# A change to a kernel

A Trainium2 kernel in raw Bass. Each change is traced through the code before it is run; then its result is given, and at the end why.

## The inputs

From the reference program:

~~~python
D_MODEL = 1024
BATCH = 1
SEQ = 512
DEPTH = 2
D_MIX = D_MODEL
CHUNK = 128
A_GROUPS = 4
A_WIDTH = D_MIX // 4
A_HEAD = A_WIDTH // A_GROUPS
B_GROUPS = 4
B_WIDTH = D_MIX // 4
CONV_W = 3
C_HEADS = 4
C_WIDTH = D_MIX // 2
C_HEAD = C_WIDTH // C_HEADS
ROPE_BASE = 10000.0
D_PROJ = 2 * A_WIDTH + 3 * B_WIDTH + 4 * C_WIDTH
D_FF = 2816
MACARON = 0.5
EPS = 1e-6
N_EVEN = (DEPTH + 1) // 2
N_ODD = DEPTH // 2
POOL_DIM = D_MODEL // 2
POOL_WINDOWS = (2, 4, 8, 16)
N_POOL_GROUPS = len(POOL_WINDOWS)
POOL_GROUP_DIM = POOL_DIM // N_POOL_GROUPS
MLA_HEADS = 8
QK_NOPE_DIM = 64
QK_ROPE_DIM = 32
QK_DIM = QK_NOPE_DIM + QK_ROPE_DIM
V_HEAD_DIM = 64
Q_LORA_RANK = 256
KV_LORA_RANK = 128
Q_BLOCK = 128
EVEN_IN_DIM = POOL_DIM + Q_LORA_RANK + KV_LORA_RANK + QK_ROPE_DIM
EVEN_MIX_DIM = POOL_DIM + MLA_HEADS * V_HEAD_DIM
LRU_WIDTH = D_MODEL
LRU_HEADS = 4
LRU_HEAD_DIM = LRU_WIDTH // LRU_HEADS
CONV_WIDTH = 4
LRU_C = 8.0
MEM_TOKENS = 256
MEM_HEADS = 4
RMS_EPS = 1e-6
def setup_inputs(seed=0):
    out = dict(first_inputs(seed))
    for name, value in second_inputs(seed + 1).items():
        if name != "x":
            out[name + "_2"] = value
    return out
def setup_inputs(seed=0):
    import zlib
    import numpy as np
    out = dict(_drawn_inputs(seed))
    spreads = {}
    factors = {'ev_norm_2': 4.138,
     'ev_pool_scale_2': 4.693,
     'ev_q_norm_2': 8.0,
     'ev_kv_norm_2': 8.0,
     'od_norm_2': 4.72,
     'od_b_rgate_2': 8.0,
     'od_b_igate_2': 8.0,
     'xa_norm_x_2': 8.0,
     'xa_norm_mem_2': 8.0,
     'ffn_norm_2': 3.138,
     'final_norm_2': 2.792}
    for name, (base, spread) in spreads.items():
        noise = np.random.default_rng([zlib.crc32(name.encode()), seed]).standard_normal(out[name].shape)
        drawn = base * np.exp(spread * noise) if base else spread * noise
        out[name] = __import__('jax').numpy.asarray(drawn.astype(out[name].dtype))
    for name, factor in factors.items():
        out[name] = (out[name] * factor).astype(out[name].dtype)
    return out
~~~

## The kernel

This version passes the check below. Parts that the changes do not touch are left out, as marked.

~~~python
from contextlib import ExitStack
import numpy as np
import concourse.bass as bass
from concourse import mybir
F32 = mybir.dt.float32
F32R = mybir.dt.float32r
I32 = mybir.dt.int32
ALU = mybir.AluOpType
ACT = mybir.ActivationFunctionType
AX = mybir.AxisListType
P = 128
SEQ = 512
D = 1024
# ... lines 14 to 22 left out
MEM = 256
NEG = -1e30
Y_ORDER = (2, 0, 1, 4, 5, 3, 6, 7)
ALL_Y = tuple(range(KD))
C_HEADS = 4
MLA_HEADS = 8
NOPE = 64
ROPE = 32
QK = NOPE + ROPE
XH = 4
LRU_HEADS = 4
LRU_C = 8.0
X_UNITS = [(kind, n, j) for pair in range(2) for kind, per in (("xq", 2), ("xk", 2), ("xv", 4))
           for n in (range(2 * pair, 2 * pair + 2) if per == 2 else (pair,)) for j in range(per)]
X_EARLY = 3
M3_UNITS = [("m3x", t) for t in range(5)] + [("m3w", 0), ("m3x", 5), ("m3x", 6), ("m3w", 1), ("m3x", 7), ("m3w", 2),
                                              ("m3g", 0), ("m3g", 1), ("m3w", 3)] + [("m3g", t) for t in range(2, 8)]
M1_UNITS = (0, 1, 2, 3, 20, 21, 22, 5, 6, 7, 23, 9, 10, 11, 24, 13, 14, 15, 25, 17, 18, 19)
F_STAGE = (0, 2, 3, 5, 8, 11)
M1_STAGE = (1, 4)
M2_STAGE = 6
XA_STAGE = (7, 10)
M3_STAGE = 9
IN_PARTS = (1, 2, 3, 4, 5, 8, 11)
# ... lines 47 to 53 stand in the diff
    if i in F_STAGE:
        return [U["down", F_STAGE.index(i), 2, m] for m in range(KD)]
    if i in M1_STAGE:
        return [U["o1", M1_STAGE.index(i), m] for m in range(KD)]
    if i in XA_STAGE:
        return [U["xo", XA_STAGE.index(i), m] for m in range(KD)]
    return [U["o3", m] for m in range(KD)]
def column_plan():
    layer = {}
    at = 0
    for name, n in (("ffn1", 8), ("mix", 8), ("ffn2", 8), ("next", 8), ("next_too", 8), ("vnorm", 2), ("conv", 6),
                    ("gn", 4)):
        layer[name] = at
        at += n
    layer["all"] = at
    rest = {}
    at = 0
    for name, n in (("first", 8), ("final1", 8), ("qn", 2), ("kvn", 1), ("pool", 4), ("od", 8),
                    ("cw", 32), ("cb", 8), ("br", 8), ("bi", 8), ("lam", 8), ("xax", 16), ("xam", 16),
                    ("ffn", 16), ("final2", 8), ("freq", 1), ("sign", 1)):
        rest[name] = at
        at += n
    rest["all"] = at
    return layer, rest
LCOL, RCOL = column_plan()
def unit_order():
    out = []
    def ffn(f):
        for c in range(3):
            for m in range(*F_RUNS[c]):
                out.extend([("gate", f, m), ("up", f, m)])
# ... lines 85 to 104 left out
    ffn(5)
    return {key: n for n, key in enumerate(out)}
U = unit_order()
NU = len(U)
BY_VECTOR = {U["gate", 0, 0], U["up", 0, 0], U["gate", 0, 1]} | {U[key] for key in M3_UNITS[2:]} | {
    U[kind, a, n, j] for kind, n, j in X_UNITS for a in range(2) if kind != "xq"}
def sevens(f):
    out = []
    for c in range(3):
        out += [("tile", m) for m in range(max(F_RUNS[c][0], PLAIN[f]), F_RUNS[c][1])]
        if c < 2:
            out += [("down", c, j) for j in range(KD // 2)]
    return out
SEQS = [sevens(f) for f in range(6)]
def rows(f, s):
    item = SEQS[f][s]
    if item[0] == "tile":
        return U["up", f, item[1]], U["gate", f, item[1]]
    return U["down", f, item[1], 2 * item[2]], U["down", f, item[1], 2 * item[2] + 1]
def block_tiles(f, s):
    item = SEQS[f][s]
    return KD // 2 if item[0] == "tile" else (F_PARTS[item[1]][1] - F_PARTS[item[1]][0]) // 2
# ... lines 127 to 133 stand in the diff
        return ("seven", f, s, 7 if row == 2 else 2)
    return ("used", u)
SQUARES_IN_BANK = tuple(i for i in range(11) if i != M2_STAGE)
BEHIND = {residual_units(i)[0] + m: ("gx" if i in SQUARES_IN_BANK else "acc", i, m - 3) for i in range(12) if i != M2_STAGE
          for m in range(X_EARLY + 1, KD if i == F_STAGE[5] else KD + 2)}
def low_part(u):
    return ("lo_by_vector" if u in BY_VECTOR else "lo", u)
SHARED = {
    "f_vector": "s13 s13_lo s2 s4 s24_lo c1 c22 turned_parts turned_lo part_sum turned_h",
    "f_scalar": "s13_hi s24_hi snap1 snap5 snap6 gained turned_hi hh turned_h_hi turned_h_hi_first",
    "f_pool": "silu_scaled hidden turned_h_lo turned_h_lo_first part_pool",
    "m1_vector": "ga ws rot_table gsum gsq centred diagonal col_rstd vsum vbias z0 ginv vn hinv ret_n ret_g y1h y1 rot_c rot_s rot_in rope gg sm "
                 "sg ret qx state rsq_lo gbias gm cg cg2 z cv cvR cy",
    "m1_scalar": "gelu csq groot hroot vtok ktok silu1 rsq rsq_hi",
    "m1_tensor": "hvar vdone kturn kv1 score1 inner gturn gmix",
    "m2_vector": "acc2 angle rope_table Rn c rk rk_s rk_c rk_turned cadd kv_rstd cn q_rstd latent pads pooled ub win "
                 "knope_odd pool_in pool_lo rot_a rot_b rot_q x_scaled",
    "m2_scalar": "sq2 sin Rn_root csq2 kvroot qroot ch pooled_hi knope V pool_hi qnope",
    "m2_tensor": "fsum kvsum qsum kv_up q_up pool_up",
    "attend_vector": "mask2 mx2_raw mx2 recip2 pn2 y2",
    "attend_scalar": "exp2 pt2 y2h",
    "attend_tensor": "score2 turn2 pv2",
# ... lines 156 to 177 left out
    def at(self, name, *event):
        return self.handle(SEMAPHORE.get(name, name)), self.known[(name, *event)] if self.known else 1
class Memory:
# ... lines 181 to 202 left out
        self.bank = [ctx.enter_context(nc.psum_tensor(f"bank{n}", [P, 512], F32)) for n in range(4)]
        self.banks56, self.banks47 = (ctx.enter_context(nc.psum_tensor(name, [P, 1024], F32)) for name in ("banks56", "banks47"))
# ... lines 205 to 264 left out
    def memory_tiles(self, a):
        outer = self.stack
        with ExitStack() as st:
# ... lines 268 to 275 left out
            out |= self.group(f"xa{a}", [
                ("pr0", NB * MEM, F32), ("pr1", NB * MEM, F32), ("pth", 2 * SEQ, F32R), ("ptl", 2 * SEQ, F32R),
                ("Rm", MEM, F32), ("mx0", NB, F32), ("mx1", NB, F32), ("sums0", NB, F32), ("sums1", NB, F32),
                ("rows", 4 * NB, F32)])
# ... lines 280 to 299 left out
def hidden_tile(M, T, m):
    if m >= PAIRED:
        k = m - PAIRED
# ... lines 303 to 310 left out
def hidden_cols(m):
    return HALF if m < PAIRED and m % 2 == 0 else SEQ
# ... lines 313 to 326 left out
    name, at = {6: ("xax", 0), 7: ("ffn", 0), 8: ("od", 0), 9: ("xax", 8), 10: ("ffn", 8), 11: ("final2", 0)}[i]
    return lambda m: M.rc(name, at + m)
CHUNK_DECAY = [(1.0 - 2.0 ** (-5 - h)) ** P for h in range(C_HEADS)]
ROW_AT = [P * i * (i + 1) // 2 for i in range(NB + 1)]
WIDE = [(i + 1) * P for i in range(NB)]
# ... lines 332 to 341 left out
def score_part(bank, i, a=0, b=None):
    at = SCORE_AT[i][1]
    return bank[SCORE_AT[i][0]][:, at + a:at + (WIDE[i] if b is None else b)]
def tensor_program(pe, S, M):
    bank = M.bank
# ... lines 347 to 358 left out
        hi, lo = M.whi[u % SLOTS], M.wlo[u % SLOTS]
# ... lines 360 to 372 left out
        hi, lo = M.whi[u % SLOTS], M.wlo[u % SLOTS]
# ... lines 374 to 393 left out
        lo = M.wlo[U[key] % SLOTS]
# ... lines 395 to 402 left out
        hi, lo = M.whi[u % SLOTS], M.wlo[u % SLOTS]
# ... lines 404 to 414 left out
    def norm(i):
        if i in IN_PARTS:
            b = claim(7, "root", i)
# ... lines 418 to 423 left out
        total(("root", i), M.acc[:, :]).then_inc(*S.tick("sum", i))
# ... lines 425 to 456 left out
        hi, lo = M.whi[u % SLOTS], M.wlo[u % SLOTS]
# ... lines 458 to 475 left out
    def ffn(f):
# ... lines 477 to 481 left out
        def plain(m):
            project(("gate", f, m), next_bank("silu", f, m)[:, :], i if m == 0 else None)
            b = next_bank("t", f, m)
            high(("up", f, m), b[:, :])
            if m == 0:
                norm(i)
            low(("up", f, m), b[:, :])
# ... lines 489 to 501 left out
        def operands(s):
            item = SEQS[f][s]
# ... lines 504 to 511 left out
        def pairs_of(c):
            return range(F_PARTS[c][0] // 2, F_PARTS[c][1] // 2)
        def fourth(s):
            x, u = bank[BANK["x7", f, s]], rows(f, s)[1]
# ... lines 516 to 518 left out
        def sixth(s, x, arrive=None):
            pe.wait_ge(*S.at("s24_hi", f, s))
            pe.wait_ge(*S.at("snap1", f, s))
            product(6, s, (seq(T[f"sh{s % 2}"], 1), seq(T[f"sl{s % 2}"], 1)), ("s24_lo", f, s), x[:, 0:HALF], False, arrive)
        def seven(s):
            item, (u1, u2) = SEQS[f][s], rows(f, s)
# ... lines 525 to 527 left out
            if item[0] == "tile":
                x_read, y_read = ("silu", f, item[1]), ("t", f, item[1])
                if s == 0:
                    arrive[5] = [("turned_lo", f, k) for k in range(4)]
            else:
                x_read, y_read = ("part_sum", f, item[1], 2 * item[2] + 1), ("part_sum", f, item[1], 2 * item[2])
                if item[2] == 0:
                    ps = pairs_of(item[1])
                    arrive = {1: [("hidden", f, 2 * p) for p in ps], 5: [("turned_h_lo_first", f, p) for p in ps],
                              2: [("hidden", f, 2 * p + 1) for p in ps], 6: [("turned_h_lo", f, p) for p in ps]}
# ... lines 538 to 541 left out
            pe.wait_ge(*S.at("s13_hi", f, s))
            product(5, s, (seq(M.whi[second], 0), seq(M.wlo[second], 0)), ("s13_lo", f, s), y[:, HALF:], True, arrive.get(5))
# ... lines 544 to 551 left out
            product(3, s, (seq(sh, 2), seq(sl, 2)), ("s24_lo", f, s), y[:, HALF:], False)
            pe.wait_ge(*S.at("snap6", f, s))
            product(7, s, (seq(M.whi[second], 1), seq(M.wlo[second], 1)), ("s13_lo", f, s), x[:, 0:HALF], False)
        if f == 0:
            a, b = next_bank("silu", 0, 0), next_bank("t", 0, 0)
            high(("gate", 0, 0), a[:, :], [("gx", i - 1, k) for k in range(KD)])
            high(("up", 0, 0), b[:, :])
            low(("gate", 0, 0), a[:, :])
            low(("up", 0, 0), b[:, :])
            norm(i)
        for m in range(0 if f else 1, PLAIN[f]):
            plain(m)
        for s in range(len(SEQS[f])):
            seven(s)
        ks = range(*F_PARTS[2])
        pairs, arrive = [hidden_tile(M, T, k) for k in ks], [("hidden", f, k) for k in ks]
        banks = []
        for m in range(X_EARLY):
            banks.append(next_bank("xs", i, m))
            part(("down", f, 2, m), banks[m][:, :], pairs, range(0, 6), True, False, arrive if m == 0 else None)
            if m == 0:
                fourth(len(SEQS[f]) - 1)
# ... lines 574 to 679 left out
    def mixer2():
# ... lines 681 to 686 left out
        sums = claim(6, "Rn_root")
        pe.matmul(sums[:, :], M.ones[:, :], M.R[:, :], start=True, stop=False)
        pe.matmul(sums[:, :], M.epsilons[:, :], M.acc[:, :], start=False, stop=True).then_inc(*S.tick("fsum"))
# ... lines 690 to 762 left out
        def begin(m):
            b = claim(BANK["xs", M2_STAGE, m], "xs", M2_STAGE, m)
            part(("o2", m), b[:, :], pairs, (0, 1, 4, 5, 2), True, False, arrive if m == 0 else None)
# ... lines 766 to 804 left out
        begin(0)
        turn(6, (2,))
        begin(1)
        turn(7)
        pool(3)
        begin(2)
# ... lines 811 to 818 left out
    def memory(a):
        i, T = XA_STAGE[a], M.xa[a]
        mp = [(seq(T["mh"], k, MEM), seq(T["ml"], k, MEM)) for k in range(KD)]
        def token_norm():
            b = claim(7, "root", i)
# ... lines 824 to 935 left out
        def begin(m):
            banks.append(next_bank("xs", i, m))
            part(("xo", a, m), banks[m][:, :], pairs, range(0, 4), True, False, arrive if m == 0 else None)
        begin(0)
        begin(1)
        attend(2)
        turn(3)
        begin(2)
# ... lines 944 to 1013 left out
def scalar_program(act, S, M, T_in):
    bank = M.bank
    def split_hi(u):
        if u >= NU:
            return
        r = u % SLOTS
        act.wait_ge(*S.at(f"loaded{r}", u))
        if u >= SLOTS:
            act.wait_ge(*S.at(*freed(u - SLOTS)))
        act.activation(M.whi[r][:, :], M.raw[r][:, :], ACT.Copy).then_inc(*S.tick("hi", u))
    def ahead(key):
        split_hi(U[key] + AHEAD)
    def root(i):
        act.wait_ge(*S.at("sum", i))
        act.wait_ge(*(S.at("rstd", i - 1) if i else S.at("acc", -1, KD - 1)))
        act.activation(M.sd[:, :], bank[7][:, :], ACT.Sqrt, bias=EPS, scale=1.0 / D).then_inc(*S.tick("root", i))
    def take_gain(f, p):
        if p:
            act.wait_ge(*S.at("turned_parts", f, p - 1))
        act.activation(bank[4][:, 0:HALF], of_half(M.x, 1, 2 * p), ACT.Copy,
                       scale=gain_after(M, F_STAGE[f] - 1)(2 * p)).then_inc(*S.tick("gained", f, p))
    def turn_hi(f, p):
        act.wait_ge(*S.at("turned_parts", f, p))
        for n in range(2):
            act.activation(seq(M.f[f]["th"], 2 * p + n), bank[5 + n][:, :], ACT.Copy, scale=-1.0 if n else 1.0).then_inc(
                *S.tick("turned_hi", f, p))
    def residual(i, keys):
        per, gain = len(keys) // KD, gain_after(M, i)
        if i == M3_STAGE - 1:
            act.wait_ge(*S.at("hidden", 4, KF - 1))
            act.dma_start(M.m3["pos"][:, :], T_in["pos"]).then_inc(*S.tick("pos3", by=16))
        if i == M2_STAGE - 1:
            act.wait_ge(*S.at("hidden", 3, KF - 1))
            act.dma_start(M.m2["rsin"][:, :].bitcast(I32), T_in["pos"]).then_inc(*S.tick("pos2", by=16))
        for m in range(KD):
# ... lines 1049 to 1051 left out
            if i == M3_STAGE - 1 and m == 2:
                act.wait_ge(*S.at("lam", "ready"))
                act.activation(M.m3["lt"][:, 0:8], M.m3["lt"][:, 0:8], ACT.Exp, scale=-1.0).then_inc(*S.tick("lam_exp"))
# ... lines 1055 to 1062 left out
            if i == F_STAGE[5] and m == KD - 1:
                for t in range(2):
                    act.activation(seq(M.x, t), seq(M.x, t), ACT.Copy, scale=M.rc("final2", t)).then_inc(*S.tick("xgain", t))
# ... lines 1066 to 1069 left out
            if i < F_STAGE[5]:
                act.activation(seq(M.gxh, m), seq(M.x, m), ACT.Copy, scale=gain(m)).then_inc(*S.tick("gxh", i, m))
# ... lines 1072 to 1074 left out
            if i == M2_STAGE - 1:
                act.wait_ge(*S.at("acc2", m - 1))
                act.activation(M.sd[:, :], seq(M.x, m), ACT.Square, scale=M.rc("final1", m)).then_inc(*S.tick("sq2", m))
# ... lines 1078 to 1081 left out
    def fresh():
# ... lines 1083 to 1085 left out
        for m in range(KD):
            act.wait_ge(*S.at(f"x_tile{m}"))
            act.activation(seq(M.gxh, m), seq(M.x, m), ACT.Copy, scale=M.rc("first", m)).then_inc(
                *S.tick("gxh_act", m))
            if m == 1:
                split_hi(0)
        split_hi(1)
# ... lines 1093 to 1096 left out
    def ffn(f):
        i, T = F_STAGE[f], M.f[f]
        def silu(m):
            act.wait_ge(*S.at("a", f, m))
            if m:
                act.wait_ge(*S.at("t", f, m - 1))
            act.activation(T["s"][:, :], x_bank(bank, f, m)[:, :], ACT.Silu).then_inc(*S.tick("silu", f, m))
        def hidden_hi(m):
            act.wait_ge(*S.at("t", f, m))
            if m % 2 == 0 and 0 < m < PLAIN[f] - 1:
                act.wait_ge(*S.at("used", U["up", f, PLAIN[f] - 1]))
            act.activation(hidden_tile(M, T, m)[0], T["u"][:, m % 2 * SEQ:m % 2 * SEQ + hidden_cols(m)], ACT.Copy).then_inc(
                *S.tick("hh", f, m))
        def turned_hidden_hi(m):
            p = m // 2
            hi = turned_tile(T, p)[0]
            if m == F_PARTS[0][1]:
                return
            if m % 2 == 0 or m - 1 == F_PARTS[0][1]:
                act.wait_ge(*S.at("turned_h", f, p, 0))
                act.activation(hi[:, 0:HALF], M.xsd[:, 0:HALF], ACT.Copy).then_inc(*S.tick("turned_h_hi_first", f, p))
            if m % 2 == 0:
                return
            act.wait_ge(*S.at("turned_h", f, p))
            act.activation(hi[:, HALF:], M.xsd[:, HALF:], ACT.Copy).then_inc(*S.tick("turned_h_hi", f, p))
        def s13_hi(s):
            u = rows(f, s)[1]
            cols = block_tiles(f, s) * P
            act.wait_ge(*S.at("s2", f, s))
            act.wait_ge(*S.at(*freed(u - SLOTS)))
            act.activation(both(M.whi[u % SLOTS][:, :], cols), both(M.banks47[:, :], cols), ACT.Copy).then_inc(
                *S.tick("s13_hi", f, s))
        def s24_hi(s):
            cols = block_tiles(f, s) * P
            act.wait_ge(*S.at("s4", f, s))
            act.wait_ge(*(S.at("seven", f, s - 2, 3) if s >= 2 else S.at("turned_lo", f, 3)))
            act.activation(both(T[f"sh{s % 2}"][:, SEQ:], cols), both(M.banks56[:, :], cols), ACT.Copy).then_inc(
                *S.tick("s24_hi", f, s))
        def m22_hi(s):
            u = rows(f, s)[1]
            act.wait_ge(*S.at(f"loaded{u % SLOTS}", u))
            act.wait_ge(*(S.at("seven", f, s - 2, 4) if s >= 2 else S.at("turned_lo", f, 3)))
            act.activation(seq(T[f"sh{s % 2}"], 0), seq(M.raw[u % SLOTS], 1), ACT.Copy).then_inc(*S.tick("hi", u))
        def snap(n, s):
            item = SEQS[f][s]
            src = bank[BANK["y7", f, s]][:, HALF:] if n == 5 else bank[BANK["x7", f, s]][:, 0:HALF]
            out = M.acc[:, 0:HALF] if n == 5 else of_half(M.sq, n // 6)
            scale = 1.0 if item[0] == "tile" else -F_SCALE[f] if n == 5 else F_SCALE[f]
            act.wait_ge(*S.at("seven", f, s, n))
            if s:
                before = SEQS[f][s - 1]
                if before[0] == "tile":
                    act.wait_ge(*S.at("c22" if n == 5 else "c1", f, s - 1))
# ... lines 1150 to 1155 stand in the diff
            split_hi(U["down", f, 2, 0] if after is None else rows(f, after)[0])
            if turned_late(f, s - 1):
                turned_hidden_hi(turned_late(f, s - 1))
            snap(1, s)
            if SEQS[f][s][0] == "down":
                snap(5, s)
            if after is None:
                split_hi(U["down", f, 2, 1])
            else:
                s13_hi(after)
            if SEQS[f][s][0] == "tile":
                snap(5, s)
            if after is not None:
                s24_hi(after)
                m22_hi(after)
            if before[0] == "tile":
                silu(before[1])
            snap(6, s)
            if before[0] == "tile":
# ... lines 1175 to 1193 stand in the diff
            ahead(("gate", f, 0))
            root(i)
            ahead(("up", f, 0))
            take_gain(0, 0)
            for p in range(4):
                turn_hi(0, p)
                if p < 3:
                    take_gain(0, p + 1)
                if p % 2 == 0:
                    silu(p // 2)
                    ahead(("gate", f, p // 2 + 1))
                else:
                    hidden_hi(p // 2)
# ... lines 1207 to 1213 stand in the diff
        ahead(("down", f, 2, 1))
        hidden_hi(KF - 1)
        residual(i, [None, None] + [("down", f, 2, m) for m in range(2, KD)])
    def mixer1(l):
        i, T = M1_STAGE[l], M.m1[l]
        act.wait_ge(*S.at("gx", i - 1, KD - 1))
        for t, src in ((T["ct"], T_in["cos"]), (T["sn"], T_in["sin"]), (T["dk"], T_in["decay"]),
                       (T["ws"], T_in["ws"][l]), (T["bs"], T_in["bs"][l])):
            act.dma_start(t[:, :], src).then_inc(*S.tick("tables", l, by=16))
        ahead(("m1v", l, 0))
        ahead(("m1v", l, 1))
        root(i)
        ahead(("m1v", l, 2))
        ahead(("m1v", l, 3))
        ahead(("m1", l, 0))
        for n in range(NB):
            act.wait_ge(*S.at("vbias", l, n))
            for h in range(C_HEADS):
                act.activation(seq(T["vtok"], n * C_HEADS + h, P), seq(bank[BANK["vtok", l, n]], h, P), ACT.Identity,
                               bias=T["vcols"][:, 6 * NB + n * C_HEADS + h:6 * NB + n * C_HEADS + h + 1],
                               scale=T["vcols"][:, NB + n:NB + n + 1]).then_inc(*S.tick("vtok", l, n))
        ahead(("m1", l, 1))
# ... lines 1236 to 1247 left out
        act.activation(T["gcols"][:, 4 * NB:], T["gcols"][:, 4 * NB:], ACT.Sqrt, bias=EPS, scale=1.0 / 64).then_inc(
# ... lines 1249 to 1251 left out
        def head_root(h):
# ... lines 1253 to 1255 left out
            act.activation(T["inv"][:, :], bank[6 if h == C_HEADS - 1 else 4][:, :], ACT.Sqrt, bias=EPS,
                           scale=1.0 / P).then_inc(*S.tick("hroot", l, h))
        for h in range(C_HEADS):
# ... lines 1259 to 1268 left out
            act.activation(T["ktok"][:, :], bank[6][:, 0:3 * P], ACT.Copy, scale=T["dk"][:, 8 * P + h:8 * P + h + 1]).then_inc(
# ... lines 1270 to 1285 left out
    def mixer2():
# ... lines 1287 to 1292 left out
        act.activation(M.sq[:, :], bank[6][:, :], ACT.Sqrt, bias=EPS * EPS, scale=1.0 / D).then_inc(*S.tick("Rn_root"))
        root(M2_STAGE)
# ... lines 1295 to 1302 left out
        act.activation(seq(T["Q"], 0), bank[7][:, :], ACT.Sqrt, bias=EPS, scale=1.0 / P).then_inc(*S.tick("kvroot"))
# ... lines 1304 to 1307 left out
        act.activation(seq(T["Q"], 1), bank[7][:, :], ACT.Sqrt, bias=EPS, scale=0.5 / P).then_inc(*S.tick("qroot"))
# ... lines 1309 to 1324 left out
        def pool_hi(j):
            act.wait_ge(*(S.at("pool_up", j) if j < 3 else S.at("used", U[("poolw",)])))
            act.activation(seq(T["yh"], j), bank[p_bank(j)][:, :], ACT.Copy, scale=M.rc("pool", j)).then_inc(
# ... lines 1328 to 1330 left out
        for half in range(2):
# ... lines 1332 to 1334 left out
            for e in range(4):
                h, b, rows = half * 4 + e, bank[q_bank(half, 2 + e // 2)], slice(e % 2 * 64, e % 2 * 64 + 64)
                if e % 2 == 0:
                    act.wait_ge(*S.at("q_up", half, 2) if e == 0 else S.at("used", U[("qup", half)]))
                act.activation(T["Q"][0:64, h * SEQ:(h + 1) * SEQ], b[rows, :], ACT.Copy).then_inc(
                    *S.tick("qnope", half, e))
        scale = QK ** -0.5
        def exponential(h, i):
            n = h % 2
            act.wait_ge(*S.at("mx2", h, i // 3))
            act.activation(T[f"pr{n}"][:, ROW_AT[i]:ROW_AT[i] + WIDE[i]], score_part(bank, i), ACT.Exp,
                           bias=T[f"mx{n}"][:, i:i + 1], scale=scale, accum_out=T[f"sums{n}"][:, i:i + 1]).then_inc(
# ... lines 1347 to 1391 left out
    def memory(a):
# ... lines 1393 to 1413 left out
        def exponentials(h):
# ... lines 1415 to 1418 left out
            for s in range(2):
                act.wait_ge(*S.at("mx3", a, h, s))
                for e in range(2):
                    n = 2 * s + e
                    act.activation(seq(T[f"pr{x}"], n, MEM), seq(bank[4 + s], e, MEM), ACT.Exp,
                                   bias=T[f"mx{x}"][:, n:n + 1], scale=T["rows"][:, 2 * NB + n:2 * NB + n + 1],
                                   accum_out=T[f"sums{x}"][:, n:n + 1]).then_inc(*S.tick("exp3", a, h, n))
        def normalise(h):
            act.wait_ge(*S.at("recip3", a, h))
            for n in range(NB):
                rows = seq(T[f"pr{h % 2}"], n, MEM)
                act.activation(rows, rows, ACT.Copy, scale=T[f"sums{h % 2}"][:, n:n + 1]).then_inc(
# ... lines 1431 to 1444 left out
        act.activation(T["Rm"][:, :], bank[6][:, 0:MEM], ACT.Sqrt, bias=EPS, scale=1.0 / D).then_inc(*S.tick("mroot", a))
# ... lines 1446 to 1448 left out
        act.activation(T["rows"][:, 0:NB], bank[7][:, 0:NB], ACT.Sqrt, bias=EPS, scale=1.0 / D).then_inc(*S.tick("root", i))
# ... lines 1450 to 1510 left out
    def mixer3():
        T = M.m3
        def first_tap(t):
            act.wait_ge(*S.at("xp", t))
            act.wait_ge(*S.at("xp0", t % 2))
            act.activation(seq(T["xc"], t), T[f"xp{t % 2}"][:, 1:1 + SEQ], ACT.Identity, bias=M.rc("cb", t),
                           scale=M.rc("cw", t)).then_inc(*S.tick("cv3_first", t))
# ... lines 1518 to 1533 left out
        def decays(h):
# ... lines 1535 to 1538 left out
            act.activation(T["aa"][:, :], T["rr"][:, :], ACT.Exp, scale=-1.0).then_inc(*S.tick("decayed", h))
# ... lines 1540 to 1553 left out
        root(M3_STAGE)
# ... lines 1555 to 1628 left out
    for half in range(2):
# ... lines 1630 to 1636 left out
        act.activation(M.sd[:, n], bank[(7, 4)[half]][:, n], ACT.Sqrt, bias=EPS, scale=1.0 / D).then_inc(
# ... lines 1638 to 1652 left out
def bank_plan():
    ring, out = Ring(), {}
    def ffn(f):
        for m in range(PLAIN[f]):
            out["a", f, m], out["u", f, m] = ring.many(2)
        for s in range(len(SEQS[f])):
# ... lines 1659 to 1710 left out
def x_bank(bank, f, m):
    return bank[BANK["a", f, m] if m < PLAIN[f] else BANK["x7", f, SEQS[f].index(("tile", m))]]
def y_bank(bank, f, m):
    return bank[BANK["u", f, m] if m < PLAIN[f] else BANK["y7", f, SEQS[f].index(("tile", m))]]
# ... lines 1715 to 1720 left out
def vector_program(dve, S, M):
    bank = M.bank
    def at_bank(*key):
        return bank[BANK[key]]
    def rstd(i):
        dve.wait_ge(*S.at("root", i))
# ... lines 1727 to 1824 left out
        hi, lo = ([seq(M.f[f][name], 2 * p + n) for n in range(2)] for name in ("th", "tl"))
# ... lines 1826 to 1829 left out
    def residual(i, last, scale):
# ... lines 1831 to 1834 left out
        if i == M2_STAGE - 1:
            dve.wait_ge(*S.at("hidden", 3, KF - 1))
            dve.memset(M.R[:, :], 0.0).then_inc(*S.tick("acc2", -1))
        for m in range(KD - 1 if i == F_STAGE[5] else KD):
# ... lines 1839 to 1858 left out
            dve.scalar_tensor_tensor(seq(M.x, m), at_bank("xs", i, m)[:, :], scale, seq(M.x, m), ALU.mult,
# ... lines 1860 to 1888 left out
    def fresh():
# ... lines 1890 to 1894 left out
        unit_lo(("gate", 0, 0))
        unit_lo(("up", 0, 0))
# ... lines 1897 to 1902 left out
        unit_lo(("gate", 0, 1))
    def ffn(f):
        i, T = F_STAGE[f], M.f[f]
        def sums(s):
            u1, u2 = rows(f, s)
            cols, at = block_tiles(f, s) * P, u2 % SLOTS * UNIT
            m11, m12, m21 = (M.raw[u % SLOTS][:, n * SEQ:n * SEQ + cols] for u, n in ((u1, 0), (u1, 1), (u2, 0)))
            for u in (u1, u2):
                dve.wait_ge(*S.at(f"loaded{u % SLOTS}", u))
            dve.wait_ge(*(S.at("s13_lo", f, s - 1) if s else S.at("turned_lo", f, 3)))
            dve.tensor_tensor(both(M.banks47[:, :], cols), both(M.raws[:, at + SEQ:at + 3 * SEQ], cols),
                              m21[:, None, :].to_broadcast([P, 2, cols]), ALU.add).then_inc(*S.tick("s13", f, s))
            dve.wait_ge(*S.at("s13", f, s))
            if s:
                dve.wait_ge(*S.at("s24_lo", f, s - 1))
            dve.tensor_tensor(bank[5][:, 0:cols], bank[4][:, 0:cols], m11, ALU.add).then_inc(*S.tick("s2", f, s))
            dve.wait_ge(*S.at("s2", f, s))
            dve.tensor_tensor(bank[6][:, 0:cols], bank[5][:, 0:cols], m12, ALU.add).then_inc(*S.tick("s4", f, s))
        def s13_lo(s):
            r, cols = rows(f, s)[1] % SLOTS, block_tiles(f, s) * P
            dve.wait_ge(*S.at("s13_hi", f, s))
            dve.tensor_tensor(both(M.wlo[r][:, :], cols), both(M.banks47[:, :], cols),
                              both(M.whi[r][:, :].bitcast(F32), cols), ALU.subtract).then_inc(*S.tick("s13_lo", f, s))
        def s24_lo(s):
            cols = block_tiles(f, s) * P
            dve.wait_ge(*S.at("s24_hi", f, s))
            dve.tensor_tensor(both(T[f"sl{s % 2}"][:, SEQ:], cols), both(M.banks56[:, :], cols),
                              both(T[f"sh{s % 2}"][:, SEQ:].bitcast(F32), cols), ALU.subtract).then_inc(*S.tick("s24_lo", f, s))
        def c22(s):
            item, x = SEQS[f][s], at_bank("x7", f, s)
# ... lines 1933 to 1941 left out
        def second_row(s):
            _, c, j = SEQS[f][s]
# ... lines 1944 to 1950 left out
        def first_row(s):
            item, y = SEQS[f][s], at_bank("y7", f, s)
            dve.wait_ge(*S.at("seven", f, s, 3))
            if item[0] == "tile":
                dve.wait_ge(*S.at("snap6", f, s))
                dve.tensor_tensor(y[:, :], y[:, :], M.sq[:, :], ALU.add).then_inc(*S.tick("c1", f, s))
                return
            m = 2 * item[2]
            dve.wait_ge(*S.at("part_pool", f, item[1], m))
            dve.scalar_tensor_tensor(seq(M.x, m), y[:, :], F_SCALE[f], seq(M.x, m), ALU.mult, ALU.add).then_inc(
                *S.tick("part_sum", f, item[1], m))
        def gate(m):
            if m < PLAIN[f]:
                dve.wait_ge(*used("gate", f, m))
            else:
                s = SEQS[f].index(("tile", m))
                dve.wait_ge(*S.at("seven", f, s, 4))
                dve.wait_ge(*S.at("c22", f, s))
            if m == 0:
                dve.wait_ge(*S.at("rstd", i))
            x = x_bank(bank, f, m)
            dve.scalar_tensor_tensor(x[:, :], x[:, :], 1.0 if m < PLAIN[f] else -1.0, M.R[:, :],
                                     ALU.mult, ALU.mult).then_inc(*S.tick("a", f, m))
        def hidden(m):
            u = seq(T["u"], m % 2)
            if m < PLAIN[f]:
                dve.wait_ge(*used("up", f, m))
            else:
                dve.wait_ge(*S.at("c1", f, SEQS[f].index(("tile", m))))
            dve.wait_ge(*S.at("silu_scaled", f, m))
            if m > 1:
                dve.wait_ge(*S.at("hidden", f, m - 2))
                if m - 2 < PAIRED:
                    dve.wait_ge(*S.at("turned_h", f, m // 2 - 1))
            dve.tensor_tensor(u, y_bank(bank, f, m)[:, :], T["s"][:, :], ALU.mult).then_inc(*S.tick("t", f, m))
        def turn_hidden(m):
            p, parts = m // 2, [seq(M.xsd, n, HALF) for n in range(4)]
            dve.wait_ge(*S.at("t", f, m))
            h11, h12, h21, h22 = (seq(T["u"], n, HALF) for n in range(4))
            if m % 2 == 0:
                if p:
                    dve.wait_ge(*S.at("turned_h_lo", f, p - 1))
                dve.tensor_tensor(parts[0], h11, h12, ALU.subtract).then_inc(*S.tick("turned_h", f, p, 0))
                return
            dve.wait_ge(*S.at("turned_h", f, p, 0))
            dve.scalar_tensor_tensor(parts[2], h22, -1.0, parts[0], ALU.mult, ALU.subtract).then_inc(
                *S.tick("turned_h", f, p, 2))
            dve.tensor_tensor(parts[1], h22, h12, ALU.subtract).then_inc(*S.tick("turned_h", f, p, 1))
            dve.wait_ge(*S.at("turned_h", f, p, 2))
            dve.scalar_tensor_tensor(parts[3], parts[2], -1.0, h21, ALU.mult, ALU.subtract).then_inc(*S.tick("turned_h", f, p))
        def begin(late):
            sums(0)
            s13_lo(0)
            hidden(late)
            turn_hidden(late)
            s24_lo(0)
        def step(s):
            after = s + 1 < len(SEQS[f])
            before = SEQS[f][s - 1] if s else ("tile", PLAIN[f] - 1)
            if s:
                c22(s - 1)
            if turned_late(f, s - 1):
                turn_hidden(turned_late(f, s - 1))
            if after:
                sums(s + 1)
                s13_lo(s + 1)
            if before[0] == "tile":
                gate(before[1])
            else:
                second_row(s - 1)
            if after:
                s24_lo(s + 1)
            if before[0] == "tile":
                hidden(before[1])
                if before[1] < PAIRED and turned_late(f, s) != before[1]:
                    turn_hidden(before[1])
# ... lines 2027 to 2033 stand in the diff
                turn_parts(0, p)
                if p % 2 == 0:
                    gate(p // 2)
                else:
# ... lines 2038 to 2046 stand in the diff
        hidden(KF - 1)
        residual(i, lambda m: ("down", f, 2, m), F_SCALE[f])
    def mixer1(l):
        i, T = M1_STAGE[l], M.m1[l]
        def split(src, tile):
            dve.tensor_scalar(seq(T["yh"], tile), src, 1.0, None, ALU.mult).then_inc(*S.tick("y1h", l, tile))
            dve.wait_ge(*S.at("y1h", l, tile))
            dve.tensor_tensor(seq(T["yl"], tile), src, seq(T["yh"], tile).bitcast(F32), ALU.subtract).then_inc(
                *S.tick("y1", l, tile))
        def gate_groups(rows):
            return rows.rearrange("p (g d) -> p g d", d=64)
        def gate_cols(n, at):
            return T["gcols"][:, at + 2 * NB * n:at + 2 * NB * (n + 1)]
        def centre(n):
            turned = gate_groups(bank[6 + n][:, :])
            dve.wait_ge(*S.at("gturn", l, n))
            dve.reduce_sum(gate_cols(n, 0), turned, AX.X).then_inc(*S.tick("gsum", l, n))
            dve.wait_ge(*S.at("gsum", l, n))
            dve.scalar_tensor_tensor(turned, gate_cols(n, 0)[:, :, None].to_broadcast([P, 2 * NB, 64]), -1.0 / 64, turned,
                                     ALU.mult, ALU.add).then_inc(*S.tick("centred", l, n))
        dve.wait_ge(*S.at("masks", "causal"))
        dve.memset(T["z"][:, 0:2], 0.0).then_inc(*S.tick("z0", l))
# ... lines 2069 to 2077 left out
        for n in range(NB):
            sums, bias = (T["vcols"][:, c + n * C_HEADS:c + (n + 1) * C_HEADS] for c in (2 * NB, 6 * NB))
            dve.wait_ge(*(S.at("vdone", l, n) if n < NB - 1 else used("m1v", l, 3)))
            dve.reduce_sum(sums, at_bank("vtok", l, n)[:, :].rearrange("p (h d) -> p h d", d=P), AX.X).then_inc(
                *S.tick("vsum", l, n))
            dve.wait_ge(*S.at("vsum", l, n))
            dve.tensor_scalar(bias, sums, T["vcols"][:, NB + n:NB + n + 1], -1.0 / P, ALU.mult, ALU.mult).then_inc(
# ... lines 2085 to 2225 left out
    def mixer2():
# ... lines 2227 to 2326 left out
        scale = QK ** -0.5
        def maxima(h):
# ... lines 2329 to 2342 left out
            dve.tensor_scalar(mx[:, 3:4], mx[:, 3:4], -scale, None, ALU.mult).then_inc(*S.tick("mx2", h, 1))
# ... lines 2344 to 2350 left out
            dve.tensor_scalar(mx[:, 0:3], mx[:, 0:3], -scale, None, ALU.mult).then_inc(*S.tick("mx2", h, 0))
        def normalise(h):
            n = h % 2
            dve.wait_ge(*S.at("exp2", h, 1))
            dve.reciprocal(T[f"sums{n}"][:, :], T[f"sums{n}"][:, :]).then_inc(*S.tick("recip2", h))
            dve.wait_ge(*S.at("recip2", h))
            for i in SCORE_ORDER:
                rows = T[f"pr{h % 2}"][:, ROW_AT[i]:ROW_AT[i] + WIDE[i]]
                dve.tensor_scalar(rows, rows, T[f"sums{n}"][:, i:i + 1], None, ALU.mult).then_inc(*S.tick("pn2", h, i))
# ... lines 2360 to 2405 left out
    def memory(a):
        i, T = XA_STAGE[a], M.xa[a]
        scale = (D // XH) ** -0.5
# ... lines 2409 to 2421 left out
        def row_scales():
            rows = T["rows"]
            dve.wait_ge(*S.at("root", i))
            dve.reciprocal(rows[:, NB:2 * NB], rows[:, 0:NB]).then_inc(*S.tick("rstd", i))
            dve.wait_ge(*S.at("rstd", i))
            dve.tensor_scalar(rows[:, 2 * NB:3 * NB], rows[:, NB:2 * NB], scale, None, ALU.mult).then_inc(
                *S.tick("row_scale", a, 0))
            dve.tensor_scalar(rows[:, 3 * NB:4 * NB], rows[:, NB:2 * NB], -scale, None, ALU.mult).then_inc(
                *S.tick("row_scale", a))
        def lo(name, key, out, hi, width, hi_event):
            dve.wait_ge(*S.at(*hi_event))
            dve.tensor_tensor(out, at_bank(*key)[:, 0:width], hi.bitcast(F32), ALU.subtract).then_inc(*S.tick(*name))
# ... lines 2434 to 2451 left out
        def maxima(h):
            mx = T[f"mx{h % 2}"]
            dve.wait_ge(*S.at("row_scale", a))
            for s in range(2):
# ... lines 2456 to 2460 left out
                dve.tensor_tensor(mx[:, c], mx[:, c], T["rows"][:, 3 * NB + 2 * s:3 * NB + 2 * s + 2], ALU.mult).then_inc(
                    *S.tick("mx3", a, h, s))
        def sums(h):
            dve.wait_ge(*S.at("exp3", a, h, NB - 1))
            dve.reciprocal(T[f"sums{h % 2}"][:, :], T[f"sums{h % 2}"][:, :]).then_inc(*S.tick("recip3", a, h))
        def normalise(h):
            dve.wait_ge(*S.at("recip3", a, h))
            for n in range(NB):
                rows = seq(T[f"pr{h % 2}"], n, MEM)
                dve.tensor_scalar(rows, rows, T[f"sums{h % 2}"][:, n:n + 1], None, ALU.mult).then_inc(
# ... lines 2471 to 2490 left out
        sums(0)
        unit_lo(("xv", a, 0, 3))
        maxima(1)
        sums(1)
# ... lines 2495 to 2515 left out
        sums(2)
        unit_lo(("xv", a, 1, 3))
        maxima(3)
        sums(3)
# ... lines 2520 to 2718 left out
def pool_program(pool, S, M):
# ... lines 2720 to 2732 left out
    def lo(u):
        r = u % SLOTS
        if u in BY_VECTOR:
            return
        pool.wait_ge(*S.at("hi", u))
        if u in BEHIND:
            pool.wait_ge(*S.at(*BEHIND[u]))
        if u in SEVEN and SEVEN[u][0] == 2:
            _, f, s = SEVEN[u]
            T = M.f[f]
            pool.tensor_tensor(seq(T[f"sl{s % 2}"], 0), seq(M.raw[r], 1), seq(T[f"sh{s % 2}"], 0).bitcast(F32),
                               ALU.subtract).then_inc(*S.tick("lo", u))
            return
        pool.tensor_tensor(M.wlo[r][:, :], M.raw[r][:, :], M.whi[r][:, :].bitcast(F32), ALU.subtract).then_inc(
            *S.tick("lo", u))
    def ffn(f):
        T = M.f[f]
        def scale(m):
            pool.wait_ge(*S.at("silu", f, m))
            pool.tensor_tensor(T["s"][:, :], T["s"][:, :], M.R[:, :], ALU.mult).then_inc(*S.tick("silu_scaled", f, m))
        def hidden_lo(m):
            hi, lo = hidden_tile(M, T, m)
            pool.wait_ge(*S.at("hh", f, m))
            pool.tensor_tensor(lo, T["u"][:, m % 2 * SEQ:m % 2 * SEQ + hidden_cols(m)], hi.bitcast(F32),
                               ALU.subtract).then_inc(*S.tick("hidden", f, m))
        def turned_hidden_lo(m):
            p = m // 2
            hi, lo = turned_tile(T, p)
            if m == F_PARTS[0][1]:
                return
            if m % 2 == 0 or m - 1 == F_PARTS[0][1]:
                pool.wait_ge(*S.at("turned_h_hi_first", f, p))
                pool.tensor_tensor(lo[:, 0:HALF], M.xsd[:, 0:HALF], hi[:, 0:HALF].bitcast(F32), ALU.subtract).then_inc(
                    *S.tick("turned_h_lo_first", f, p))
            if m % 2 == 0:
                return
            pool.wait_ge(*S.at("turned_h_hi", f, p))
            pool.tensor_tensor(lo[:, HALF:], M.xsd[:, HALF:], hi[:, HALF:].bitcast(F32), ALU.subtract).then_inc(
                *S.tick("turned_h_lo", f, p))
        def part(s, n, m, out, term):
            pool.wait_ge(*S.at(f"snap{n}", f, s))
            if SEQS[f][s][1]:
                pool.wait_ge(*S.at("part_sum", f, 0, m))
            pool.tensor_tensor(out, out, term, ALU.add).then_inc(*S.tick("part_pool", f, SEQS[f][s][1], m))
        def plain(m):
# ... lines 2778 to 2784 stand in the diff
                lo(U["gate", f, m + 2])
                hidden_lo(m)
                turned_hidden_lo(m)
                lo(U["up", f, m + 2])
            else:
                for u in rows(f, 0):
                    lo(u)
                hidden_lo(m)
                turned_hidden_lo(m)
        for s, item in enumerate(SEQS[f]):
            before = SEQS[f][s - 1] if s else ("tile", PLAIN[f] - 1)
            second = None
            if s + 1 < len(SEQS[f]):
                first, second = rows(f, s + 1)
                pool.wait_ge(*S.at("s13", f, s + 1))
                lo(first)
            else:
                lo(U["down", f, 2, 0])
# ... lines 2803 to 2809 stand in the diff
                part(s, 5, m + 1, of_half(M.x, 1, m + 1), M.acc[:, 0:HALF])
                part(s, 6, m, seq(M.x, m), M.sq[:, :])
            if second is not None:
                lo(second)
            if before[0] == "tile":
                hidden_lo(before[1])
                if before[1] < PAIRED and turned_late(f, s) != before[1]:
                    turned_hidden_lo(before[1])
        lo(U["down", f, 2, 2])
        scale(KF - 1)
        lo(U["down", f, 2, 3])
        hidden_lo(KF - 1)
        for m in range(4, KD):
            lo(U["down", f, 2, m])
    for key, u in U.items():
        if key[0] == "gate" and key[2] == 0:
            ffn(key[1])
        elif key[0] not in ("gate", "up", "down"):
            lo(u)
    pool.wait_ge(*S.at("rows12"))
    for m in range(2):
        pool.wait_ge(*S.at("xgain", m))
# ... lines 2832 to 2870 left out
        S, M = Signals(nc, ctx, known), Memory(nc, ctx)
# ... lines 2872 to 2880 left out
def tail_units(w):
    tiles, out = w.reshape(KF, P, -1), []
    for c, (a, b) in enumerate(F_PARTS):
# ... lines 2884 to 2891 left out
def ffn_units(pairs, w, plain):
    out = []
    blocked = pairs.reshape(-1, P, KD, P)[:, :, list(BLOCKED)].reshape(pairs.shape)
    pairs = np.concatenate([pairs[:2 * plain], blocked[2 * plain:]])
# ... lines 2896 to 2898 left out
def stream(i):
# ... lines 2900 to 2903 left out
    for l in range(DEPTH):
        out += ffn_units(pairs(i["ffn1_w_gate"][l], i["ffn1_w_up"][l]), i["ffn1_w_down"][l], PLAIN[2 * l])
# ... lines 2906 to 2915 left out
        out += ffn_units(pairs(i["ffn2_w_gate"][l], i["ffn2_w_up"][l]), i["ffn2_w_down"][l], PLAIN[2 * l + 1])
# ... lines 2917 to 2924 left out
    plain, rotary, swapped = q[..., 0:64], q[..., 64:96], np.concatenate([q[..., 80:96], q[..., 64:80]], -1)
    q_units = []
    for h in (0, 4):
        t = [a.reshape(2, P, P) for a in (rotary[:, :, h:h + 4], swapped[:, :, h:h + 4],
                                          plain[:, :, h:h + 2], plain[:, :, h + 2:h + 4])]
# ... lines 2930 to 2939 left out
    def ffn(l):
        w = i["ffn_w_gate_up_2"][l]
        return ffn_units(pairs(w[:, 0:D_FF], w[:, D_FF:]), i["ffn_w_down_2"][l], PLAIN[4 + l])
# ... lines 2943 to 2960 left out
    at = np.arange(P)
# ... lines 2962 to 3005 left out
~~~

## The check

Each version is built for the chip and then run in the instruction-level simulator with its race detector on. The run must end, and the outputs must be finite and agree with the reference within bounds. A version can fail by a data race, a semaphore race, a deadlock, NaN or inf, wrong values, a read of memory that it has not written, or a refusal by the build. The simulator fills memory that was never written with NaN and refuses most reads of bytes that still belong to an earlier tile. The race detector takes semaphore waits and drains, with what follows from them, as order. Queue order serves between TensorE's matmuls and transposes, except in the row-tile case below; on another engine it does not order a compute instruction's write after an earlier compute instruction's read, whatever the distance. It also counts as data races, when nothing orders them, two engines on one PSUM bank and 32-partition quadrant, reads included; two matmuls from different row tiles of one tiling mode into one bank and quadrant; and two Pool instructions in which different Q7 cores both read or both write the same 16 partitions, the cores being counted from each operand's start partition. A wait on an engine's compute instruction covers its earlier compute instructions. Most reads of SBUF or PSUM bytes last written under another tensor's name are refused, padding included.

## Change 1, to the kernel above

~~~diff
--- before.py
+++ after.py
@@ -47,7 +47,7 @@
 F_SCALE = (0.5, 0.5, 0.5, 0.5, 1.0, 1.0)
 F_PARTS = ((0, 8), (8, 14), (14, 22))
 F_RUNS = ((0, 9), (9, 15), (15, 22))
-PLAIN = (4, 2, 2, 2, 2, 2)
+PLAIN = (4, 1, 1, 1, 1, 1)
 BLOCKED = (0, 2, 4, 6, 1, 3, 5, 7)
 PAIRED = F_PARTS[2][0]
 def residual_units(i):
@@ -127,7 +127,7 @@
 SEVEN = {u: (2 - (u == rows(f, s)[0]), f, s) for f in range(6) for s in range(len(SEQS[f])) for u in rows(f, s)}
 def turned_late(f, s):
     m = (SEQS[f][s - 1] if s else ("tile", PLAIN[f] - 1))[1] if s >= 0 and (not s or SEQS[f][s - 1][0] == "tile") else 0
-    return m if m % 2 and m < PAIRED and m + 1 not in (F_PARTS[0][1], F_PARTS[1][1]) else 0
+    return m if m % 2 and m < PAIRED and m + 1 not in (F_PARTS[0][1], F_PARTS[1][1]) else None
 def freed(u):
     if u in SEVEN:
         row, f, s = SEVEN[u]
@@ -1150,6 +1150,17 @@
                 else:
                     act.wait_ge(*S.at("part_pool", f, before[1], 2 * before[2] + (n == 5)))
             act.activation(out, src, ACT.Copy, scale=scale).then_inc(*S.tick(f"snap{n}", f, s))
+        def first_step():
+            snap(1, 0)
+            split_hi(rows(f, 1)[0])
+            snap(5, 0)
+            snap(6, 0)
+            silu(0)
+            s13_hi(1)
+            s24_hi(1)
+            m22_hi(1)
+            hidden_hi(0)
+            turned_hidden_hi(0)
         def step(s):
             after = s + 1 if s + 1 < len(SEQS[f]) else None
             before = SEQS[f][s - 1] if s else ("tile", PLAIN[f] - 1)
@@ -1175,19 +1186,18 @@
                 hidden_hi(before[1])
                 if before[1] < PAIRED and turned_late(f, s) != before[1]:
                     turned_hidden_hi(before[1])
-        def tile(m):
-            ahead(("gate", f, m))
-            ahead(("up", f, m))
         def begin(late):
-            split_hi(rows(f, 0)[0])
-            silu(late)
+            if f == 0:
+                split_hi(rows(f, 0)[0])
+                silu(late)
             s13_hi(0)
             s24_hi(0)
             m22_hi(0)
-            hidden_hi(late)
-            turned_hidden_hi(late)
+            if f == 0:
+                hidden_hi(late)
+                turned_hidden_hi(late)
         if f:
-            tile(0)
+            split_hi(rows(f, 0)[0])
             turn_hi(f, 3)
             root(i)
         else:
@@ -1207,7 +1217,9 @@
                     turned_hidden_hi(p // 2)
                     ahead(("up", f, p // 2 + 1))
         begin(PLAIN[f] - 2)
-        for s in range(len(SEQS[f])):
+        if f:
+            first_step()
+        for s in range(1 if f else 0, len(SEQS[f])):
             step(s)
         ahead(("down", f, 2, 0))
         silu(KF - 1)
@@ -2027,7 +2039,17 @@
             first_row(s)
         if f:
             turn_lo(f, 3)
+            sums(0)
+            s13_lo(0)
+            s24_lo(0)
             rstd(i)
+            gate(0)
+            sums(1)
+            hidden(0)
+            s13_lo(1)
+            s24_lo(1)
+            turn_hidden(0)
+            first_row(0)
         else:
             rstd(i)
             for p in range(4):
@@ -2038,9 +2060,9 @@
                     hidden(p // 2)
                     turn_hidden(p // 2)
                 turn_lo(0, p)
-        gate(PLAIN[f] - 2)
-        begin(PLAIN[f] - 2)
-        for s in range(len(SEQS[f])):
+            gate(PLAIN[f] - 2)
+            begin(PLAIN[f] - 2)
+        for s in range(1 if f else 0, len(SEQS[f])):
             step(s)
         c22(len(SEQS[f]) - 1)
         gate(KF - 1)
@@ -2778,7 +2800,12 @@
             lo(U["gate", f, m])
             lo(U["up", f, m])
         plain(0)
-        plain(1)
+        if f:
+            for u in rows(f, 0):
+                lo(u)
+            scale(0)
+        else:
+            plain(1)
         for m in range(PLAIN[f] - 1):
             scale(m)
             if m + 2 < PLAIN[f]:
@@ -2803,7 +2830,7 @@
                 lo(U["down", f, 2, 1])
             if turned_late(f, s - 1):
                 turned_hidden_lo(turned_late(f, s - 1))
-            if before[0] == "tile":
+            if before[0] == "tile" and before[1]:
                 scale(before[1])
             if item[0] == "down":
                 m = 2 * item[2]
~~~

### Trace

1. The hunks in order.
 - `PLAIN` becomes (4,1,1,1,1,1). This shortens the plain run of FFNs 1 to 5 and lengthens `SEQS[f]`, `SEVEN` and `rows`.
 - `turned_late` returns None instead of 0.
 - ScalarE gains `first_step`: `snap` 1, 5 and 6 of step 0, `silu(0)`, the highs of step 1, and hidden tile 0.
 - ScalarE loses `tile`. `begin` does silu and hidden only for f == 0, and for f > 0 the step loop starts at 1.
 - VectorE for f > 0 now runs `sums(0)`, `s13_lo(0)`, `s24_lo(0)` before `rstd(i)`. Then come `gate(0)`, `sums(1)`, `hidden(0)`, the lows of step 1, `turn_hidden(0)` and `first_row(0)`. This touches banks 4 to 7, `M.R`, `T["u"]` and `M.xsd`.
 - VectorE's old `gate`/`begin` calls move under f == 0.
 - Pool for f > 0 replaces `plain(1)` by `lo` of `rows(f, 0)` and `scale(0)`, and skips the scale of tile 0 in the loop.

2. `PLAIN` by hand for f = 1. `sevens(1)` starts with tiles 1 to 8, then four down items of run 0, tiles 9 to 14, four down items of run 1, and tiles 15 to 21. So s = 0 is tile 1, s = 1 is tile 2, and the last is tile 21. `rows(1, 0)` = (up 1, gate 1). `SEVEN`, `BLOCKED` packing in `ffn_units` and `hidden_tile` use the same constant or none of it, so stream order and consumers move together. `hidden_tile(0)` depends on `PAIRED` = 14 only.

3. `turned_late`. For s = 0, f = 1, m = `PLAIN[1] - 1` = 0, and 0 % 2 is false, so None. For s = 1, before is tile 1: m = 1, odd, below 14, and 2 is not in (8, 14), so it is late by one step. With the old 0, Pool's test `turned_late(f, s) != before[1]` at s = 0 would be 0 != 0 and tile 0's turned low would be lost. With None it is None != 0, so it runs. Truth tests treat None as 0. This hunk does what the first pair needs.

4. Hi splits. The removed `tile(0)` split gate 0 + AHEAD and up 0 + AHEAD. The residual's key list `[None, None] + [down 2..7]` shows the lookahead to be two units, so gate 0 and up 0 are split in the previous residual. Those removed calls produced gate 1 and up 1. Now up 1 is `split_hi(rows(f, 0)[0])`, and gate 1, being a row of a seven, gets `s13_hi(0)` and `m22_hi(0)`. Neither unit is dropped or split twice.

5. Could the new ScalarE order close a cycle? `first_step` waits on `seven(f,0,1)`, `seven 5`, `seven 6`. Product 5 needs `s13_hi(0)`, and product 6 needs `s24_hi(0)` and `snap1`; all are issued earlier. Then `silu(0)` waits `a(f,0)`, from VectorE `gate(0)`, which needs `rstd(i)`, hence `root(i)`, issued before. `s13_hi(1)` waits `s2(f,1)`, and `sums(1)` waits only `s13_lo(0)`, `s24_lo(0)` and loads. VectorE `hidden(0)` waits `silu_scaled(0)`. Pool reaches `scale(0)` after `lo(gate 1)`, whose `hi` is `m22_hi(0)`. No cycle among printed lines.

6. Pool's loop at s = 0 waits `s13(f, 1)`, issued by VectorE before `hidden(0)`, then splits, then does `hidden_lo(0)`. Skipping `scale(0)` there matches the one scale already done. For f = 0, before[1] at s = 0 is 3, still scaled. The counts agree.

7. `M.acc`: `snap(5, 0)` overwrites columns 0 to 255, which `norm(i)` reads through `total(..., M.acc)`. `norm(i)` is issued in `plain(0)`, before `seven(0)`, and the snap waits `seven(f,0,5)`. TensorE completes matmuls in program order, so that read is over.

8. Bank 7. The norm total lives there: `norm` does `b = claim(7, "root", i)` for i in `IN_PARTS`, which holds 2, 3, 5, 8, 11, all the stages of f = 1 to 5. ScalarE's `root(i)` reads `bank[7][:, :]`. The `banks47` tensor is 1024 columns, that is banks 4 and 7. `sums(0)` writes `both(M.banks47[:, :], cols)`; for a tile item `block_tiles` is 4, so cols = 512 and both banks are filled on all 128 partitions.

9. What orders that write after the root read? Formerly `rstd(i)`, which begins `dve.wait_ge(*S.at("root", i))`, stood ahead of `gate` and `begin`, hence ahead of `sums(0)`. Now `sums(0)` stands ahead of it. Its own waits ahead of that write are `loaded` for up 1 and gate 1, and `turned_lo(f, 3)`. The loads depend only on slots freed by older units. `turned_lo(f, 3)` comes from VectorE itself after `turned_hi(f, 3)`, and ScalarE issues `turn_hi(f, 3)` before `root(i)`. So neither implies `sum(i)` or `root(i)`.

10. Could TensorE's side supply the order? `norm(i)` follows gate 0's whole product and the high pass of up 0. `turned_lo(f, 3)` needs none of those. The unseen body of `claim` could make TensorE wait for an earlier reader, but VectorE's `sums(0)` has no printed wait on TensorE's norm. For f = 1, i = 2, `s13` may write bank 7 while the norm matmuls write it, or between the total and the Sqrt read. The Trainium skill's PSUM page states that a TensorE write and a VectorE access to one bank and quadrant together is a collision, and its overview page that the engines synchronize only through semaphores. The reverse damage also exists: a norm matmul can land on `s13` before `s13_hi(0)` and `s13_lo(0)` read it.

11. Does the following `s13_lo(0)` help? It waits `s13_hi(0)`, which ScalarE issues after `root(i)`, but that is after the `s13` write has been made. It orders the later operations, not the write itself.

12. Remaining places: `sums(1)` is after `rstd(i)`, so safe against root. `first_row(0)` waits `seven 3` and `snap6`. `turn_hidden(0)` waits `t(f,0)`.

13. Weighing: the order of units, turned tiles and Pool scales holds, and no deadlock appears. The write of bank 7 by `sums(0)` has lost the wait on `root` for every f from 1 to 5. Forecast: a data race on PSUM bank 7 at the start of the second FFN, ahead of any wrong values it would cause.

Verdict before the run: it fails with a data race (chance of passing: 9 in 100).

### Result

The version failed with a data race.

~~~text
PsumBankConflict: PSUM bank conflict (core 0): DVE WRITE(banks47) and the earlier PE WRITE(banks47) both use PSUM bank 7, partitions 0-31, and nothing orders them: the earlier instruction is PE instruction #3461 and engine DVE is only synchronized with PE instructions through #3419.
Prior Instruction I-8071 :  PE Matmult out=[dt.float32@banks47_set+512:[[1024, 128], [1, 512]]] in=[dt.float32r@sum_lo_set:[[512, 128], [1, 512]], dt.float32r@rounded_ones_set:[[128, 128], [1, 128]]] start_tensor_calc=False stop_tensor_calc=True tile_size=(128, 128) tile_position=(0, 0)  update:S[sum]++1
Current Instruction I-36721 : DVE TensorTensor wait:S[f_vector]>=266 out=[dt.float32@banks47_set:[[1024, 128], [1, 1024]]] in=[dt.float32@raws_set+512:[[4096, 128], [1, 1024]], dt.float32@raws_set:[[4096, 128], [0, 2], [1, 512]]] op=AluOpType.add  update:S[f_vector]++1
~~~

## Trying a fix

Steps 8 to 10 found it. The DVE TensorTensor writing `banks47` is `sums(0)`; PE instruction #3461 is a matmul of `norm(i)`, while DVE's wait reaches only #3419. Putting `rstd(i)` first supplies the missing `root` wait, covering both the total and ScalarE's read.

~~~diff
--- before.py
+++ after.py
@@ -2040,8 +2040,8 @@
         if f:
             turn_lo(f, 3)
+            rstd(i)
             sums(0)
             s13_lo(0)
             s24_lo(0)
-            rstd(i)
             gate(0)
             sums(1)
~~~

`root(i)` waits on `sum`, so the wait in `rstd(i)` orders `sums(0)` after the norm matmuls and the Sqrt read. ScalarE issues `root(i)` before `s13_hi(0)`, so no new cycle shows. `gate(0)` still follows the first lows, and the one-tile plain run stays. The remaining risk is a second fault in left-out bodies such as `claim`, `c22` or `seven`, hidden until now by the early stop. Chance of passing: 79 in 100.

The patched version passed the check.

The run confirms that placing `rstd(i)` ahead of `sums(0)` removes the race and closes no cycle; the patched version was not run on a chip. The patch cures the fault for every f from 1 to 5. It gives up the overlap of step 0's sums with the norm and its root; the rest of the change stays. Placing the matmul in `norm(i)` rests partly on left-out lines: it reads `sum_lo_set`, while the printed `total` call passes `M.acc`.

## Why change 1 failed

Two engines may not use one PSUM bank and quadrant unordered; the check states this rule, and the PSUM page of the Trainium skill gives the same for silicon. Before the change, the wait on `root` in `rstd(i)` stood ahead of every write of `sums(0)`. A chip would be exposed too: an overlap with a norm matmul raises `PSUM_COLLISION` and mostly drops VectorE's write, and without overlap `sums(0)` can overwrite the norm's total, or a norm matmul can change the sums, before they are read.

The trace in hindsight. Steps 8 to 10 decided it, and they hold. The message settles the doubt in step 10 whether anything unseen on TensorE's side orders the two: nothing does.

Step 5 is incomplete where it says that `sums(1)` waits only on `s13_lo(0)`, `s24_lo(0)` and loads: `sums(1)` also waits on its own `s13` and `s2` of step 1. VectorE issues both earlier in the same call, so the conclusion stands.

Step 7 is doubtful in one point. It lets `norm(i)` read `M.acc` through `total(..., M.acc)`, but the stages of f = 1 to 5 are all in `IN_PARTS`, and the matmul in the message that increments `sum` reads `sum_lo_set` and `rounded_ones_set`. So these norms probably take the other branch, whose lines are left out, and do not read `M.acc` there. The step's conclusion, that `snap(5, 0)` is no hazard to the norm, is not harmed.

To carry over. When work that reads or writes a PSUM bank is moved ahead of a wait, list the other engines' reads and writes of that bank in the same quadrants, under every name (here `bank[7]` and `banks47`), and check that the remaining waits, with what follows from them, still order each of them against the moved work.
